# A change to a kernel

A Trainium2 kernel in Tile. Each change is traced through the code before it is run; then its result is given, and at the end why.

## The inputs

From the reference program:

~~~python
D_MODEL = 1024
BATCH = 1
SEQ = 512
DEPTH = 2
N_A_LAYERS = DEPTH // 2
N_B_LAYERS = DEPTH - N_A_LAYERS
N_DENSE_FFN = (DEPTH + 1) // 2
N_MOE_FFN = DEPTH // 2
S5_GROUP = 16
S5_GROUPS = D_MODEL // S5_GROUP
S5_STATE = 64
S5_DT_MIN = 1e-3
S5_DT_MAX = 1e-1
MLA_HEADS = 8
QK_NOPE = 128
QK_ROPE = 64
V_DIM = 128
Q_LORA = 256
KV_LORA = 128
ROPE_THETA = 10000.0
Q_BLOCK = 128
FFN_DIM = 2816
N_EXPERTS = 8
TOP_K = 2
EXPERT_DIM = 3584
ROUTE_BLOCK = 128
ALPHA = (2.0 * DEPTH) ** 0.25
BETA = (8.0 * DEPTH) ** -0.25
LN_EPS = 1e-5
RMS_EPS = 1e-6
kernel_name = 'yoco_s5_mla_moe_deepnorm'
~~~

The reference program's inputs, by name, type and shape:

~~~text
x: float32 [1, 512, 1024]
s5_lam_re: float32 [1, 64, 64]
s5_lam_im: float32 [1, 64, 64]
s5_log_step: float32 [1, 64]
s5_b_re: float32 [1, 64, 64, 16]
s5_b_im: float32 [1, 64, 64, 16]
s5_c_re: float32 [1, 64, 16, 64]
s5_c_im: float32 [1, 64, 16, 64]
s5_d: float32 [1, 1024]
s5_w_glu: float32 [1, 1024, 2048]
mla_q_w_a: float32 [1, 1024, 256]
mla_q_norm: float32 [1, 256]
mla_q_w_b: float32 [1, 256, 1536]
mla_o_w: float32 [1, 1024, 1024]
kv_w_a: float32 [1024, 192]
kv_norm: float32 [128]
kv_w_b: float32 [128, 2048]
ffn_w_in: float32 [1, 1024, 5632]
ffn_w_out: float32 [1, 2816, 1024]
moe_router: float32 [1, 1024, 8]
moe_w_in: float32 [1, 8, 1024, 7168]
moe_w_out: float32 [1, 8, 3584, 1024]
ln_g: float32 [2, 2, 1024]
ln_b: float32 [2, 2, 1024]
~~~

## The kernel

This version passes the check below. Parts that the changes do not touch are left out, as marked.

~~~python
import math
from contextlib import ExitStack
import concourse.bass as bass
import concourse.tile as tile
from concourse import mybir
F = mybir.dt.float32
R = mybir.dt.float32r
H = mybir.dt.float16
I32 = mybir.dt.int32
AF = mybir.ActivationFunctionType
OP = mybir.AluOpType
AX = mybir.AxisListType
D = 1024
KD = 8
SEQ = 512
TT = 4
G, NP, GC = 64, 64, 16
L = 8
NJ = SEQ // L
FFN = 2816
NF = FFN // 128
HEADS = 8
NE = 8
ED = 3584
CH = 256
NCH = ED // CH
CAPS = (168, 152, 144, 136, 132, 128, 124, 120)
PLAN = ((4,), (0, 7), (1, 6), (3,), (2, 5))
DUE = ((0, 7), (1, 6), (3, 2), (5,), ())
RANKS = [r for ph in PLAN for r in ph]
LAST = RANKS[-1]
TAIL = 10
WAIT = 4
LNE = 608
STEPS = [s.split() for s in "S0,m0 S1,Q0 m1,Q1,S2,m2 r0,e0 Q2,S3,m3 e1,Q3,,r2 n2 n3".split(",")]
MOE = [rc for ph in PLAN for rc in sorted(((r, c) for c in range(NCH) for r in ph),
       key=lambda rc: ((rc[1] + 0.5) * (1 - TAIL / NCH if ph == PLAN[-1] and rc[0] != LAST else 1), -rc[1]))]
ALPHA = math.sqrt(2.0)
NEG = -1.0e30
WS = 1024.0
XS = 16.0
HS = 16.0
GS = 16384.0
LNS = 608
RSQRT = 519526879.0
class Halves:
    def __init__(self, a, b):
        self.t = [a, b]
    def __getitem__(self, key):
        k = key[1]
        if isinstance(k, slice):
            return self.t[k.start // 4][(key[0], slice(k.start % 4, k.start % 4 + k.stop - k.start)) + key[2:]]
        return self.t[k // 4][(key[0], k % 4) + key[2:]]
class Stream:
    def __init__(self, k, chunks):
        self.k, self.chunks = k, chunks
        self.raw, self.out = {}, {}
        self.loaded = self.split = 0
    def load(self, upto, alloc=None):
        while self.loaded < min(upto, len(self.chunks)):
            i = self.loaded
            dst = alloc() if alloc else self.k.big.tile([128, 2048], F, name="raw", tag="r8", bufs=6)
            for ap, lo, hi, view in self.chunks[i]:
                d = dst[:, lo:hi]
                self.k.nc.sync.dma_start(view(d) if view else d, ap)
            self.raw[i] = dst
            self.loaded += 1
    def convert(self, upto, alloc=None, eng=None, scale=None):
        nc = self.k.nc
        eng = eng or nc.vector
        while self.split < min(upto, len(self.chunks)):
            i = self.split
            self.load(i + 1)
            n = max(c[2] for c in self.chunks[i])
            raw = self.raw.pop(i)[:, :n]
            if alloc:
                hi, lo = (t[:, :n] for t in alloc())
            else:
                w = self.k.wp.tile([128, 2, 2048], R, name="wf", tag="wf", bufs=2)
                hi, lo = w[:, 0, :n], w[:, 1, :n]
            parts = len(scale) if scale else 1
            for j in range(parts):
                c = slice(j * n // parts, (j + 1) * n // parts)
                if scale:
                    nc.scalar.activation(hi[:, c], raw[:, c], AF.Copy, scale=scale[j])
                    nc.vector.scalar_tensor_tensor(lo[:, c], raw[:, c], scale[j], hi[:, c].bitcast(F), op0=OP.mult,
                                                   op1=OP.subtract)
                else:
                    nc.scalar.activation(hi[:, c], raw[:, c], AF.Copy)
                    eng.tensor_sub(lo[:, c], raw[:, c], hi[:, c].bitcast(F))
            self.out[i] = (hi, lo)
            self.split += 1
    def get(self, i, ahead=True):
        self.convert(i + (2 if ahead else 1))
        self.load(i + (4 if ahead else 3))
        return self.out.pop(i)
class Kernel:
    def __init__(self, tc, A, out, dev=None):
        self.tc, self.nc, self.A, self.out = tc, tc.nc, A, out
        self.dev = dev or {}
        self.pools = []
    def pool(self, name, side, **kw):
        p = self.tc.alloc_tile_pool(name=name, bufs=1, side=side, **kw)
        self.pools.append(p)
        return p
    def close(self):
        for p in reversed(self.pools):
            if not p._released:
                p.release()
    def dump(self, name, ap):
        if name in self.dev.get("dump", {}):
            self.nc.sync.dma_start(self.dev["dump"][name], ap)
    def consts(self):
        nc = self.nc
        p = self.cp = self.pool("consts", "left")
        jp = p.tile([128, 128], I32, name="jp")
        nc.gpsimd.iota(jp, pattern=[[1, 128]], base=0, channel_multiplier=-1)
        self.ident = p.tile([128, 128], F, name="ident")
        nc.vector.tensor_scalar(self.ident, jp, 0.0, None, op0=OP.is_equal)
        self.identr = p.tile([128, 128], R, name="identr")
        nc.vector.tensor_scalar(self.identr, jp, 0.0, None, op0=OP.is_equal)
        self.identh = p.tile([128, 128], H, name="identh")
        nc.vector.tensor_scalar(self.identh, jp, 0.0, None, op0=OP.is_equal)
        self.maskr = p.tile([128, 128], R, name="maskr")
        nc.vector.tensor_scalar(self.maskr, jp, 0.0, NEG, op0=OP.is_gt, op1=OP.mult)
        self.before = p.tile([128, 128], H, name="before")
        nc.vector.tensor_scalar(self.before, jp, 0.0, None, op0=OP.is_gt)
        self.ones = p.tile([128, 128], H, name="ones")
        nc.vector.memset(self.ones, 1.0)
        self.sm = self.pool("small", "left")
    def small(self, shape, name, dtype=F, bufs=4):
        return self.sm.tile(shape, dtype, name=name, tag=name, bufs=bufs)
    def rsqrt(self, vs, mul, add):
        V = self.nc.vector
# ... lines 135 to 140 left out
        for _ in range(3):
            if n == 1:
                for v, h, y, t in w:
                    V.scalar_tensor_tensor(t, y, y, h, op0=OP.mult, op1=OP.mult)
            else:
                for v, h, y, t in w:
                    V.tensor_mul(t, y, y)
# ... lines 148 to 152 left out
    def load_gb(self, layer, which, eng=None):
        g = self.gbp.tile([128, 2, D], F, name="gb", tag="gb", bufs=1)
        for i, n in enumerate(("ln_g", "ln_b")):
            src = self.A[n][layer, which]
            (eng or self.nc.gpsimd).dma_start(g[:, i], bass.AP(tensor=src.tensor, offset=src.offset, ap=[[0, 128], [1, D]]))
        self.gb = g
        self.junk = self.gbp.tile([128, D], mybir.dt.bfloat16, name="junk", tag="junk", bufs=1)
    def ln(self, x, sums):
        m = self.ln_sq(x, sums)
        yield
        self.ln_norm([m])
        yield
        self.ln_gb(x)
        yield
    def ln_sq(self, x, sums):
        nc = self.nc
        V = nc.vector
        nm = self.small([128, 1], "ln_nm")
        if sums.shape[1] == 2:
            V.tensor_scalar(nm, sums[:, 0:1], sums[:, 1:2], -1.0 / D, op0=OP.add, op1=OP.mult)
        else:
            V.tensor_reduce(nm, sums, axis=AX.X, op=OP.add)
            V.tensor_scalar(nm, nm, -1.0 / D, None, op0=OP.mult)
        ss = self.small([128, 1], "ln_ss")
        nc.scalar.activation(self.junk, x, AF.Square, bias=nm, accum_out=ss)
        return x, nm, ss
    def ln_norm(self, ms):
        nc = self.nc
        rs = self.rsqrt([ss for _, _, ss in ms], 1.0 / D, 1e-5)
        nbs = [self.small([128, 1], "ln_nb") for _ in ms]
        for (x, nm, ss), r, nb in zip(ms, rs, nbs):
            nc.vector.tensor_mul(nb, nm, r)
        for (x, nm, ss), r, nb in zip(ms, rs, nbs):
            nc.scalar.activation(x, x, AF.Identity, scale=r, bias=nb)
    def ln_gb(self, x, cut=LNS):
        nc = self.nc
        g, b = self.gb[:x.shape[0], 0], self.gb[:x.shape[0], 1]
        for eng, c in ((nc.vector, slice(0, cut)), (nc.gpsimd, slice(cut, D)))[cut == 0:]:
            eng.tensor_mul(x[:, c], x[:, c], g[:, c])
            eng.tensor_add(x[:, c], x[:, c], b[:, c])
    def bank(self, name="ps"):
        return self.ps.tile([128, 512], F, name=name, tag="ps", bufs=8)
    def transpose_tt(self, src, tt):
        nc = self.nc
        for hf in range(2):
            p = self.bank()
            for i in range(4):
                k = hf * 4 + i
                nc.tensor.transpose(p[:, i * 128:(i + 1) * 128], src[:, k * 128:(k + 1) * 128], self.ident)
            pv = p.rearrange("p (k t) -> p k t", k=4)
            hi = self.xh[:, hf * 4:hf * 4 + 4, tt * 128:(tt + 1) * 128]
            nc.scalar.activation(hi, pv, AF.Copy)
            nc.vector.tensor_sub(self.xl[:, hf * 4:hf * 4 + 4, tt * 128:(tt + 1) * 128], pv, hi.bitcast(F))
    def warm(self, n):
        p = self.bank("warm").rearrange("p (a b) -> p a b", a=4)
        for _ in range(n):
            self.nc.tensor.matmul(p, self.identr, self.identr[:, None].to_broadcast([128, 4, 128]), start=True, stop=True)
    def mm3(self, out, lh, ll, rh, rl, first, last, **kw):
        mm = self.nc.tensor.matmul
        mm(out, lh, rh, start=first, stop=False, **kw)
        mm(out, lh, rl, start=False, stop=False, **kw)
        mm(out, ll, rh, start=False, stop=last, **kw)
    def glu_chunks(self):
        w = self.A["s5_w_glu"][0].rearrange("(k g r c) (v n) -> k r g c v n", k=4, r=2, c=GC, v=2)
        return [[(w[kp, r, :, :, v, q * 256:(q + 1) * 256], o + v * 256, o + (v + 1) * 256, None)
                 for kp in (k2, k2 + 1) for r in range(2) for v in range(2) for o in ((kp - k2) * 1024 + r * 512,)]
                for q in range(4) for k2 in (0, 2)]
    def glu_mms(self, acc, tt, kp, w):
        ts = slice(tt * 128, (tt + 1) * 128)
        for j in range(2):
            k = 2 * kp + j
            o = k % 4 * 512
            self.mm3(acc, self.xh[:, k, ts], self.xl[:, k, ts], w[0][:, o:o + 512], w[1][:, o:o + 512], k == 0, k == KD - 1)
    def glu_quarter(self, q, st, before=None):
        acc = [self.bank("glu") for _ in range(TT)]
        for kp in range(4):
            if kp % 2 == 0:
                w = st.get(2 * q + kp // 2, not before)
            if before:
                before(kp)
            for tt in range(TT):
                self.glu_mms(acc[tt], tt, kp, w)
                if kp == 3:
                    self.glu_evac(q, tt, acc[tt])
# ... lines 237 to 261 left out
    def glu_evac(self, q, tt, acc):
        nc = self.nc
        sg = self.tp.tile([128, 256], F, name="glu_s", tag="glu_s", bufs=2)
        nc.scalar.activation(sg, acc[:, 256:], AF.Sigmoid)
        nc.vector.tensor_mul(sg, acc[:, :256], sg)
        x = self.X[:, tt, q * 256:(q + 1) * 256]
        nc.vector.scalar_tensor_tensor(x, x, ALPHA, sg, op0=OP.mult, op1=OP.add, accum_out=self.lsum[:, tt, q:q + 1])
    def ffn_chunks(self):
        w = self.A["ffn_w_in"][0].rearrange("(k p) (v f) -> p k v f", p=128, v=2)
        c = []
        for f in range(NF):
            c.append([(w[:, :, v, f * 128:(f + 1) * 128], v * 1024, (v + 1) * 1024,
                       lambda d: d.rearrange("p (k f) -> p k f", k=KD)) for v in range(2)])
        w = self.A["ffn_w_out"][0].rearrange("(f p) d -> p f d", p=128)
        for f in range(0, NF, 2):
            c.append([(w[:, f:f + 2], 0, 2048, lambda d: d.rearrange("p (f d) -> p f d", f=2))])
        return c
    def ffn_in(self, st, first):
        for f in range(2):
            self.ffn_f(f, first[f], 0, 256)
            self.transpose_tt(self.X[:, 2 + f], 2 + f)
            st.convert(self.c_ffn + 3 + f)
        for f in range(2):
            self.ffn_f(f, first[f], 256, 512)
        first.clear()
        for f in range(2, NF):
            self.ffn_f(f, st.get(self.c_ffn + f), 0, 512)
    def ffn_f(self, f, w, t0, t1):
# ... lines 290 to 297 left out
        sg = self.tp.tile([128, 512], F, name="ffn_s", tag="ffn_s", bufs=2)[:, :n]
# ... lines 299 to 306 left out
    def slot(self, name, dtype=R, low=False):
        shape = [128, 4096 if dtype == H else 2048]
        if low:
            return self.sl.tile(shape, dtype, name=name, tag="s8", bufs=2)
        return self.sp.tile(shape, dtype, name=name, tag="s8", bufs=9)
    def pair(self):
        return self.slot("wh"), self.slot("wl")
# ... lines 314 to 327 left out
    def out_mms(self, acc, a, tt, w, first, last):
        ts = slice(tt * 128, (tt + 1) * 128)
        for k in range(2):
            for hf in range(2):
                s = slice(k * D + hf * 512, k * D + (hf + 1) * 512)
                self.mm3(acc[hf], a[0][:, k, ts], a[1][:, k, ts], w[0][:, s], w[1][:, s], first and k == 0, last and k == 1)
    def residual(self, tt, acc):
        sums = self.small([128, 2], "res_s")
        for hf in range(2):
            x = self.X[:, tt, hf * 512:(hf + 1) * 512]
            self.nc.vector.scalar_tensor_tensor(x, x, ALPHA, acc[hf], op0=OP.mult, op1=OP.add,
                                                accum_out=sums[:, hf:hf + 1])
        return self.ln(self.X[:, tt], sums)
    def mla_chunks(self):
        c = []
        wk = self.A["kv_w_a"].rearrange("(k p) n -> p k n", p=128)
        wq = self.A["mla_q_w_a"][0].rearrange("(k p) n -> p k n", p=128)
# ... lines 345 to 359 left out
    def mla_setup(self):
        nc = self.nc
        mp = self.mp = self.pool("mla", "left")
        self.cs = mp.tile([128, TT, 3, 32], F, name="cs")
        nc.sync.dma_start(self.cs, self.A["rope"].rearrange("(t p) v n -> p t v n", p=128))
        self.gq = mp.tile([128, 3], F, name="gq")
# ... lines 366 to 371 left out
        self.ch, self.cl = view(self.slot("ch")), view(self.slot("cl"))
        self.qa = [view(self.slot("qa")) for _ in range(2)]
        self.nt = self.slot("nt", F)
        self.rq = [self.slot("rq", F, low=True) for _ in range(2)]
    def mla_a(self, tt, wa):
# ... lines 377 to 379 left out
        for k in range(KD):
            for c0, c1, n, base in ((0, 192, 192, 0), (192, 448, 256, 768)):
                wh, wl = wa[k // 4]
                o = base + (k % 4) * n
                self.mm3(p[:, c0:c1], self.xh[:, k, ts], self.xl[:, k, ts], wh[:, o:o + n], wl[:, o:o + n],
                         k == 0 and c0 == 0, k == KD - 1, skip_group_check=True)
        b = tt % 2
        n4 = self.nt[:, b * 512:(b + 1) * 512]
# ... lines 388 to 390 left out
        nc.scalar.activation(self.junk[:, :256], p[:, 192:448], AF.Square, scale=1.0 / 16.0, accum_out=ss[:, 1:2])
        nc.scalar.activation(kr[:, 0], p[:, 128:192].rearrange("p (v n) -> p v n", v=2), AF.Copy)
        rs, = self.rsqrt([ss], 1.0, 1e-6)
        nc.vector.tensor_scalar(n4[:, 0:256], p[:, 192:448], rs[:, 1:2], None, op0=OP.mult)
        nc.vector.tensor_scalar(n4[:, 256:384], p[:, 0:128], rs[:, 0:1], None, op0=OP.mult)
        k2 = kr[:, 0]
        P = nc.gpsimd
        cos = self.cs[:, tt, 0, None, :].to_broadcast([128, 2, 32])
        sw = bass.AP(tensor=k2.tensor, offset=k2.offset + 32, ap=[k2.ap[0], [-32, 2], [1, 32]])
        P.tensor_mul(kr[:, 1], k2, cos)
# ... lines 401 to 405 left out
    def mla_a2(self, tt, n4):
        nc = self.nc
        ts = slice(tt * 128, (tt + 1) * 128)
        p = self.bank()
        for i in range(4):
            nc.tensor.transpose(p[:, i * 128:(i + 1) * 128], n4[:, i * 128:(i + 1) * 128], self.ident)
        pv = p.rearrange("p (k t) -> p k t", k=4)
        nc.scalar.activation(self.ch[:, :, ts], pv, AF.Copy)
        nc.vector.tensor_sub(self.cl[:, :, ts], pv, self.ch[:, :, ts].bitcast(F))
    def mla_rope_q(self, tt, w):
        nc = self.nc
# ... lines 417 to 419 left out
        for k in range(2):
            self.mm3(p, self.ch[:, k, ts], self.cl[:, k, ts], wh[:, k * 512:(k + 1) * 512],
                     wl[:, k * 512:(k + 1) * 512], k == 0, k == 1)
        r = self.rq[tt % 2]
        q4, t2 = (r[:, i * 512:(i + 1) * 512].rearrange("p (h v n) -> p h v n", h=HEADS, v=2) for i in range(2))
        qs = r[:, 1024:].rearrange("p (h v n) -> p h v n", h=HEADS, v=2)
        P = nc.gpsimd
        p4 = p.rearrange("p (h v n) -> p h v n", h=HEADS, v=2)
        cos = self.cs[:, tt, 0, None, :].to_broadcast([128, 2, 32])[:, None].to_broadcast([128, HEADS, 2, 32])
        sin = self.cs[:, tt, 1:3][:, None].to_broadcast([128, HEADS, 2, 32])
        sw = bass.AP(tensor=p4.tensor, offset=p4.offset + 32, ap=[p4.ap[0], [64, HEADS], [-32, 2], [1, 32]])
        nc.vector.tensor_mul(t2, sw, sin)
        nc.vector.tensor_mul(q4, p4, cos)
        P.tensor_add(q4, q4, t2)
        q3 = r[:, 0:512].rearrange("p (h n) -> p h n", h=HEADS)
        nc.scalar.activation(qs[:, :, 0].bitcast(R), q3, AF.Copy)
        P.tensor_sub(qs[:, :, 1], q3, qs[:, :, 0])
    def mla_rope_t(self, tt):
        nc = self.nc
        ts = slice(tt * 128, (tt + 1) * 128)
        for hf in range(2):
            pt = self.bank()
            for i in range(4):
                o = 1024 + (hf * 4 + i) * 128
                nc.tensor.transpose(pt[:, i * 128:(i + 1) * 128], self.rq[tt % 2][:, o:o + 128], self.ident)
            nc.scalar.activation(self.qa[hf][:, :, ts], pt.rearrange("p (h t) -> p h t", h=4), AF.Copy)
    def mla_v(self, hg, dst, w):
        nc = self.nc
        vh, vl = (d.rearrange("p (t n) -> p t n", t=TT) for d in dst)
        hs = slice(hg * 512, hg * 512 + 512)
        for tt in range(TT):
            ts = slice(tt * 128, (tt + 1) * 128)
            p = self.bank()
            self.mm3(p, self.ch[:, 2, ts], self.cl[:, 2, ts], w[0][:, hs], w[1][:, hs], True, True)
            nc.scalar.activation(vh[:, tt], p, AF.Copy)
            nc.vector.tensor_sub(vl[:, tt], p, vh[:, tt].bitcast(F))
        self.v[hg] = (vh, vl)
    def mla_qk(self, h, wq, wk):
        nc = self.nc
        out = self.slot("qk").rearrange("p (a t) -> p a t", a=4)
        p = [self.bank() for _ in range(2)]
        for k in range(2):
            s = slice(k * 1024 + h * 128, k * 1024 + (h + 1) * 128)
            self.mm3(p[0], wq[0][:, s], wq[1][:, s], self.ch[:, k], self.cl[:, k], k == 0, k == 1)
        s = slice(h * 128, h * 128 + 128)
        self.mm3(p[1], wk[0][:, s], wk[1][:, s], self.ch[:, 2], self.cl[:, 2], True, True)
        for i in range(2):
            nc.scalar.activation(out[:, 2 * i], p[i], AF.Copy)
            nc.vector.tensor_sub(out[:, 2 * i + 1], p[i], out[:, 2 * i].bitcast(F))
        return out
    def mla_scores(self, h, qb, qk):
        nc = self.nc
        n = (qb + 1) * 128
        qs = slice(qb * 128, n)
        p = self.bank()
        mm = nc.tensor.matmul
        qa = self.qa[h // 4][:, h % 4, qs]
        self.mm3(p[:, :n], qk[:, 0, qs], qk[:, 1, qs], qk[:, 2, :n], qk[:, 3, :n], True, False)
        mm(p[:, qs], self.identr, self.maskr, start=False, stop=False, skip_group_check=True)
        mm(p[:, :n], qa, self.ch[:, 3, :n], start=False, stop=False)
        mm(p[:, :n], qa, self.cl[:, 3, :n], start=False, stop=True)
        return p
    def mla_soft(self, qb, p):
        nc = self.nc
        n = (qb + 1) * 128
        nm = self.small([128, 1], "sm_m")
        nc.vector.tensor_reduce(nm, p[:, :n], axis=AX.X, op=OP.max, negate=True)
        yield True
        e = self.e[qb]
        s = self.small([128, 1], "sm_s")
        nc.scalar.activation(e, p[:, :n], AF.Exp, bias=nm, accum_out=s)
        yield True
        r = self.small([128, 1], "sm_r")
        nc.vector.reciprocal(r, s)
        if qb == 3:
            nc.scalar.activation(e, e, AF.Copy, scale=r)
        elif qb == 2:
            nc.vector.tensor_scalar(e, e, r, None, op0=OP.mult)
        else:
            nc.gpsimd.tensor_mul(e, e, r.to_broadcast([128, n]))
        yield False
    def mla_pt(self, qb):
        nc = self.nc
        p = self.bank()
        for kb in range(qb + 1):
            ks = slice(kb * 128, (kb + 1) * 128)
            nc.tensor.transpose(p[:, ks], self.e[qb][:, ks], self.ident)
        pv = p.rearrange("p (k t) -> p k t", k=4)[:, :qb + 1]
        ts = slice(qb * 128, (qb + 1) * 128)
        hi, lo = (t.rearrange("p (k t) -> p k t", k=4)[:, :qb + 1, ts] for t in self.pt)
        nc.scalar.activation(hi, pv, AF.Copy)
        return lambda: nc.vector.tensor_sub(lo, pv, hi.bitcast(F))
    def mla_pv(self, h):
        nc = self.nc
        vh, vl = self.v[h // 4]
        hs = slice((h % 4) * 128, (h % 4 + 1) * 128)
        ph, pl = (t.rearrange("p (k t) -> p k t", k=4) for t in self.pt)
        p = self.bank()
        mm = nc.tensor.matmul
        mm(p, vh[:, 0, hs], ph[:, 0], start=True, stop=False)
        for kb in range(1, 4):
            s = slice(kb * 128, 512)
            self.mm3(p[:, s], vh[:, kb, hs], vl[:, kb, hs], ph[:, kb, s], pl[:, kb, s], False, False,
                     skip_group_check=True)
        mm(p, vh[:, 0, hs], pl[:, 0], start=False, stop=False)
        mm(p, vl[:, 0, hs], ph[:, 0], start=False, stop=True)
        nc.scalar.activation(self.xh[:, h], p, AF.Copy)
        nc.vector.tensor_sub(self.xl[:, h], p, self.xh[:, h].bitcast(F))
    def mla(self, st):
        nc = self.nc
        c0 = self.c_mla
        X = self.X
        ln = []
        for tt, acc in enumerate(self.ffn_out(st)):
            ln.append(self.residual(tt, acc))
            next(ln[tt])
            if tt:
                next(ln[tt - 1])
            next(ln[tt])
            if tt in (0, 1):
                st.convert(c0 + 1 + tt, alloc=lambda: (self.slot("wah"), self.slot("wal")), eng=nc.gpsimd)
            if tt == 2:
                self.transpose_tt(X[:, 0], 0)
        self.tp.release()
        self.mla_setup()
        wa = [st.out.pop(c0 + i) for i in range(2)]
        self.transpose_tt(X[:, 1], 1)
        next(ln[3])
        self.load_gb(1, 0)
        n4 = {}
        def a(tt):
            n4[tt] = self.mla_a(tt, wa)
        def a2(tt):
            self.mla_a2(tt, n4.pop(tt))
        a(0)
        self.transpose_tt(X[:, 2], 2)
        a(1)
        st.convert(c0 + 3, scale=[self.gq[:, k:k + 1] for k in range(2)])
        wr = st.out.pop(c0 + 2)
        a2(0)
        self.transpose_tt(X[:, 3], 3)
# ... lines 561 to 565 left out
        self.dump("x2", X)
        st.convert(c0 + 4, scale=[self.gq[:, k:k + 1] for k in range(2)])
        wq = st.out.pop(c0 + 3)
        a2(2)
        self.mla_rope_q(1, wr)
        self.mla_rope_t(0)
        a2(3)
        self.nt = None
        st.load(c0 + 6)
        def halves(low):
            t = self.slot("wkv", low=low)
            return t[:, :1024], t[:, 1024:]
        skv = [self.gq[:, 2:3]]
        st.convert(c0 + 5, alloc=lambda: halves(False), scale=skv)
        st.convert(c0 + 6, alloc=lambda: halves(False), scale=skv)
        wk, wv = st.out.pop(c0 + 4), st.out.pop(c0 + 5)
        self.mla_rope_q(2, wr)
        self.mla_rope_t(1)
        self.mla_rope_q(3, wr)
        del wr
        qk = self.mla_qk(0, wq, wk)
        self.mla_rope_t(2)
        self.xh.t[1] = self.xl.t[1] = None
        self.v = {}
        self.mla_v(0, [self.big.tile([128, 2048], R, name="v0", tag="r8", bufs=6) for _ in range(2)], wv)
        self.mla_v(1, [self.slot("v1") for _ in range(2)], wv)
        del wv
        self.mla_rope_t(3)
        self.rq = None
        self.pt = [self.slot("pt", low=True) for _ in range(2)]
        ep = self.pool("softmax", "left")
        self.e = [ep.tile([128, (qb + 1) * 128], F, name=f"e{qb}") for qb in range(TT)]
        st.load(c0 + 8)
        soft = []
        for h in range(HEADS + 1):
            if h == HEADS:
                wq = wk = qk = self.qa = self.ch = self.cl = None
            for qb in range(TT):
                if h:
                    low = self.mla_pt(qb)
                soft = [m for m in soft if next(m)]
                if h:
                    low()
                if h < HEADS:
                    soft.append(self.mla_soft(qb, self.mla_scores(h, qb, qk)))
                    next(soft[-1])
            if h + 1 < HEADS:
                qk = self.mla_qk(h + 1, wq, wk)
            if h == 5:
                self.v[0] = None
                self.s5_xt(1)
            if h:
                self.mla_pv(h - 1)
            if h == 1:
                st.convert(c0 + 7)
                st.load(c0 + 9)
            if h == HEADS - 2:
                wq = wk = None
                st.convert(c0 + 8)
                st.load(c0 + 10)
            if h == HEADS - 1:
                st.convert(c0 + 9, alloc=lambda: (self.slot("wo"), self.slot("wo")))
        st.convert(c0 + 10, alloc=lambda: (self.slot("wo"), self.slot("wo")))
        self.v = self.pt = None
        ep.release()
        wo = [st.out.pop(c0 + 6 + i) for i in range(4)]
        self.route_setup()
        self.lg = None
        for tt in range(TT):
            if tt == 2:
                self.route_t(0)
            if tt == 3:
# ... lines 638 to 640 left out
            for c in range(4):
                self.out_mms(acc, (self.xh[:, 2 * c:2 * c + 2], self.xl[:, 2 * c:2 * c + 2]), tt, wo[c], c == 0, c == 3)
            ln = self.residual(tt, acc)
            next(ln)
            if tt == 3:
                self.route_t(2)
                self.route_l(1)
            list(ln)
            if tt < 3:
                self.route_x(tt)
        wo.clear()
        self.route_l(2)
        self.route_t(3)
# ... lines 654 to 656 left out
    def route_setup(self):
        nc = self.nc
        self.wr = self.mp.tile([128, KD, NE], F, name="wr")
        nc.sync.dma_start(self.wr, self.A["moe_router"][0].rearrange("(k p) e -> p k e", p=128))
        self.xfh, self.xfl = (self.slot(n, H, low=True).rearrange("p (t d) -> p t d", t=TT) for n in ("xfh", "xfl"))
        self.x3t = self.slot("x3t", F).rearrange("p (b k t) -> p b k t", b=2, k=KD)
    def route_t(self, tt):
        nc = self.nc
        x = self.X[:, tt]
        xt = self.x3t[:, tt % 2]
        for hf in range(2):
# ... lines 668 to 672 left out
            if hf:
                nc.scalar.activation(xt[:, 4:8], pv, AF.Copy)
            else:
                nc.vector.tensor_copy(xt[:, 0:4], pv)
    def route_l(self, tt):
        nc = self.nc
        if self.lg is None:
            self.lg = self.bank("lg")
        lg = self.lg
        xt = self.x3t[:, tt % 2]
        for k in range(KD):
            nc.tensor.matmul(lg[:, tt * NE:(tt + 1) * NE], xt[:, k], self.wr[:, k], start=k == 0, stop=k == KD - 1)
    def route_x(self, tt):
        nc = self.nc
        x = self.X[:, tt]
        nc.scalar.activation(self.xfh[:, tt], x, AF.Copy, scale=XS)
        nc.vector.scalar_tensor_tensor(self.xfl[:, tt], x, XS, self.xfh[:, tt], op0=OP.mult, op1=OP.subtract)
    def route(self, lg):
        nc = self.nc
        p = self.rp
        V = nc.vector
        bc = lambda a, s: a.to_broadcast(s)
        self.iof = p.tile([128, 256], F, name="iof")
        nc.gpsimd.iota(self.iof, pattern=[[1, 256]], base=0, channel_multiplier=0,
                       allow_small_or_imprecise_dtypes=True)
        self.capb = p.tile([128, NE], F, name="capb")
# ... lines 699 to 701 left out
        def t3(name):
            return p.tile(s3, F, name=name)
        def t2(name, n=TT):
            return p.tile([128, n], F, name=name)
        ev = self.iof[:, :NE]
        em = p.tile([128, NE], F, name="em")
# ... lines 708 to 712 left out
        M = p.tile(s3, H, name="M")
# ... lines 714 to 718 left out
        mc = p.tile([128, TT + 1, NE], H, name="mc")
# ... lines 720 to 732 left out
        gt = p.tile(s88, F, name="gt")
# ... lines 734 to 736 left out
        rh = p.tile(s88, F, name="rh")
        V.tensor_tensor(rh, bc(rk[:, None, :], s88), bc(ev[:, :, None], s88), op=OP.is_equal)
        tmp = p.tile(s88, F, name="tmp88")
# ... lines 740 to 742 left out
        self.order = p.tile([128, NE], I32, name="order")
# ... lines 744 to 746 left out
        self.pr = p.tile([128, TT, NE], F, name="pr")
        s4 = [128, TT, NE, NE]
        t4 = p.tile(s4, F, name="t4")
# ... lines 750 to 752 left out
        def keep():
            V.tensor_copy(cnt, pc[:, :NE])
        def late():
            tmp2 = p.tile(s88, F, name="tmp88b")
# ... lines 757 to 770 left out
            self.empty = p.tile([128, CAPS[LAST]], H, name="empty")
# ... lines 772 to 774 left out
            self.at = p.tile([128, 2 * NE], I32, name="at")
            self.gs = p.tile([128, 2 * NE], F, name="gs")
# ... lines 777 to 809 left out
            aux = self.aux = p.tile([128, TT, NE, 5], H, name="aux")
# ... lines 811 to 821 left out
            free = p.tile([128, 2], F, name="free")
# ... lines 823 to 828 left out
    def where(self, r):
        nc = self.nc
        V = nc.vector
        cap = CAPS[r]
        sel = self.hp.tile([128, TT, max(CAPS)], H, name="selw", tag="selw", bufs=1)
# ... lines 834 to 836 left out
        wt = self.hp.tile([128, 3], F, name="wt", tag="wt", bufs=2)
# ... lines 838 to 849 left out
        yield
    def one_hot(self, eng, r, tt, sel):
        cap = CAPS[r]
        eng.tensor_scalar(sel[:, tt, :cap], self.iof[:, 1:cap + 1], self.pr[:, tt, r:r + 1], None, op0=OP.is_equal)
        if r == LAST:
            self.nc.vector.scalar_tensor_tensor(sel[:, tt, :cap], self.empty, self.first[:, tt:tt + 1], sel[:, tt, :cap],
                                                op0=OP.mult, op1=OP.add)
    def dispatch(self, r, share=False):
        nc = self.nc
        cap = CAPS[r]
        sel = self.hp.tile([128, TT, max(CAPS)], H, name="sel", tag="sel", bufs=2)
# ... lines 861 to 863 left out
        t = self.xep.tile([128, 2 * KD * max(CAPS)], H, name="xe", tag="xe", bufs=4)[:, :2 * KD * cap]
# ... lines 865 to 882 left out
    def gbank(self):
        return self.pg.tile([128, 512], F, name="gu", tag="gu", bufs=3)
    def moe_load(self, upto):
        nc = self.nc
        wi = self.A["moe_w_in"][0].rearrange("e (k p) (v f) -> p e k v f", p=128, v=2)
        wo = self.A["moe_w_out"][0].rearrange("e (f p) d -> p e f d", p=128)
        while self.nload < min(upto, 3 * NE * NCH):
# ... lines 890 to 892 left out
            t = self.big.tile([128, 2048], F, name="mraw", tag="r8", bufs=6)
# ... lines 894 to 901 left out
    def moe_conv(self, i, part):
# ... lines 903 to 905 left out
        raw = self.mraw.pop((i, part))
        if part == 0:
            w = self.wp.tile([128, 2, 2, KD * CH], H, name="wi", tag="wf", bufs=2)
            w = [w[:, 0], w[:, 1]]
            w += [self.op.tile([128, 2 * D], H, name=n, tag=n, bufs=3) for n in ("woh", "wol")]
            self.mw[i] = w
        wih, wil, woh, wol = self.mw[i]
        hi, lo = (wih[:, part], wil[:, part]) if part < 2 else (woh, wol)
        nc.scalar.activation(hi, raw, AF.Copy, scale=WS)
        self.mlo.append((3 * i + part, lo, raw, hi))
    def moe_lo(self):
        if self.mlo:
            n, lo, raw, hi = self.mlo.pop(0)
            self.nc.vector.scalar_tensor_tensor(lo, raw, WS, hi, op0=OP.mult, op1=OP.subtract)
            self.moe_load(n + 7)
    def moe_in(self, i, ft):
# ... lines 922 to 932 left out
        sg = self.hp.tile([128, max(CAPS)], F, name="hs", tag="hs", bufs=3)[:, :cap]
        h = self.hp.tile([128, max(CAPS)], F, name="hf", tag="hf", bufs=3)[:, :cap]
        nc.scalar.activation(sg, p[:, :cap], AF.Silu, scale=1.0 / (WS * XS))
        nc.vector.scalar_tensor_tensor(h, p[:, cap:2 * cap], HS / (WS * XS), sg, op0=OP.mult, op1=OP.mult)
        hh = self.hp.tile([128, max(CAPS)], H, name="hh", tag="hh", bufs=5)[:, :cap]
        hl = self.hp.tile([128, max(CAPS)], H, name="hl", tag="hl", bufs=5)[:, :cap]
# ... lines 939 to 941 left out
    def moe_out(self, i):
# ... lines 943 to 946 left out
        if c == 0:
            n = 2 if direct else 3
            self.y[r] = self.py.tile([128, n, 512], F, name=f"y{n}", tag=f"y{n}", bufs=1)
# ... lines 950 to 963 left out
    def moe_add(self, r, s0, yr):
        n = min(128, CAPS[r] - s0)
        j = 2 * r + (s0 > 0)
        self.nc.gpsimd.indirect_dma_start(out=self.XD, out_offset=bass.IndirectOffsetOnAxis(ap=self.at[:n, j:j + 1], axis=0),
                                          in_=yr[:n], in_offset=None, compute_op=OP.add)
    def moe_y(self, r):
# ... lines 970 to 972 left out
        if cap <= 128:
            yr = self.hp.tile([128, D], F, name="yr", tag="yr", bufs=2)
# ... lines 975 to 979 left out
        ys = self.hp.tile([128, 3, 512], F, name="ys", tag="ys", bufs=1)
# ... lines 981 to 984 left out
    def moe_rows(self, r):
# ... lines 986 to 988 left out
        for s0 in range(0, cap, 128):
            n = min(128, cap - s0)
            yr = self.hp.tile([128, D], F, name="yr", tag="yr", bufs=2)
# ... lines 992 to 1001 left out
    def moe_sum(self):
        nc = self.nc
        V = nc.vector
# ... lines 1005 to 1009 left out
        v = self.va = self.xep.tile([128, KD * max(CAPS)], F, name="va", tag="xe", bufs=4)[:cap, :D]
# ... lines 1011 to 1013 left out
        sums, nm, ss, nb, sc = (self.hp.tile([128, TT], F, name="sum_" + n) for n in "abcde")
        self.sums = ss
        for _ in range(WAIT):
            yield
        def norm(tt, cut):
            if cut:
                nc.scalar.activation(acc[tt], acc[tt], AF.Identity, scale=sc[:, tt:tt + 1], bias=nb[:, tt:tt + 1])
            else:
                nc.gpsimd.tensor_scalar(acc[tt], acc[tt], sc[:, tt:tt + 1], nb[:, tt:tt + 1], op0=OP.mult, op1=OP.add)
        def end(tt, cut):
            self.ln_gb(acc[tt], cut)
            nc.sync.dma_start(self.out[0, tt * 128:(tt + 1) * 128], acc[tt])
        def first(tt):
            nc.scalar.activation(self.junk, acc[tt], AF.Identity, accum_out=sums[:, tt:tt + 1])
        def mean(tt):
            nc.gpsimd.tensor_scalar(nm[:, tt:tt + 1], sums[:, tt:tt + 1], -ALPHA / D, None, op0=OP.mult)
        def second(tt):
            nc.scalar.activation(self.junk, acc[tt], AF.Square, scale=ALPHA, bias=nm[:, tt:tt + 1],
                                 accum_out=ss[:, tt:tt + 1])
        def root(t0):
            c = slice(t0, t0 + 2)
            rs, = self.rsqrt([ss[:, c]], 1.0 / D, 1e-5)
            V.tensor_mul(nb[:, c], nm[:, c], rs)
            V.tensor_scalar(sc[:, c], rs, ALPHA, None, op0=OP.mult)
        def early(tt):
            norm(tt, 0)
            end(tt, 0)
# ... lines 1041 to 1069 left out
        at = [0] * len(PLAN)
# ... lines 1071 to 1119 left out
    def finish(self):
        nc = self.nc
        V = nc.vector
        p = self.hp
        cap = CAPS[LAST]
        bad = p.tile([128, TT + 2], H, name="bad")
# ... lines 1126 to 1140 left out
        def check(c, ss):
            n = ss.shape[0]
            ok = self.small([128, TT], "ok")[:n, :ss.shape[1]]
            V.tensor_scalar(ok, ss, 3.0e38, None, op0=OP.is_lt)
            V.tensor_scalar(bad[:n, c], ok, -1.0, 1.0, op0=OP.mult, op1=OP.add)
# ... lines 1146 to 1150 left out
        nb = p.tile([128, 1], F, name="nb")
        V.tensor_reduce(nb, ps[:, :TT + 2], axis=AX.X, op=OP.add)
        flag = self.rp.tile([128, 1], I32, name="flag")
        V.tensor_scalar(flag, nb, 0.0, None, op0=OP.is_gt)
        return flag
    def general(self, flag):
        nc, tc = self.nc, self.tc
        V = nc.vector
        reg = nc.values_load(flag[0:1, 0:1], min_val=0, max_val=1,
                             skip_runtime_bounds_check_because="the result of a comparison")
        with tc.If(reg > 0):
            p = self.pool("general", "right")
            ps = self.pool("general_ps", None, space=bass.MemoryType.PSUM)
            xt = p.tile([128, KD, 512], F, name="gxt")
            acc = p.tile([128, TT, D], F, name="gacc")
            for tt in range(TT):
                for k in range(KD):
                    b = ps.tile([128, 512], F, name="gp", tag="gp", bufs=6)
# ... lines 1169 to 1171 left out
            for e in range(NE):
                wi = self.A["moe_w_in"][0, e].rearrange("(k p) (v f) -> p k v f", p=128, v=2)
                wo = self.A["moe_w_out"][0, e].rearrange("(f p) d -> p f d", p=128)
                with tc.For_i(0, ED // 128, 1) as f:
                    w = p.tile([128, KD, 2, 128], F, name="gw", tag="gw", bufs=1)
                    for v in range(2):
                        nc.sync.dma_start(w[:, :, v], wi[:, :, v, bass.ds(f * 128, 128)])
                    w2 = p.tile([128, D], F, name="gw2", tag="gw2", bufs=1)
                    nc.sync.dma_start(w2, wo[:, bass.ds(f, 1)].rearrange("p o d -> p (o d)"))
                    b = [ps.tile([128, 512], F, name="gp", tag="gp", bufs=6) for _ in range(2)]
# ... lines 1182 to 1184 left out
                    h = p.tile([128, 512], F, name="gh", tag="gh", bufs=1)
                    nc.scalar.activation(h, b[0], AF.Silu)
                    V.tensor_mul(h, b[1], h)
                    for tt in range(TT):
                        for hf in range(2):
                            y = ps.tile([128, 512], F, name="gp", tag="gp", bufs=6)
# ... lines 1191 to 1201 left out
    def s5_loads(self):
        nc = self.nc
        A = self.A
        p = self.r2
        self.b = p.tile([128, 2, 32, GC], F, name="b")
        self.prm_in = p.tile([96, 128], F, name="prm_in")
        self.ls = p.tile([96, 2], F, name="ls")
# ... lines 1209 to 1212 left out
        self.d8 = p.tile([8, 128], F, name="s5_d8")
# ... lines 1214 to 1216 left out
        self.bz = self.big.tile([128, 2 * 16 * 64 + GC], F, name="s5_bz", tag="r8", bufs=6)
        nc.gpsimd.memset(self.bz, 0.0)
        self.cin = self.big.tile([128, 2048], F, name="cin", tag="r8", bufs=6).rearrange(
# ... lines 1220 to 1226 left out
        for q in range(2):
            t = self.wp.tile([128, 4096], F, name="xj", tag="wf", bufs=2)[:NJ].rearrange("j (t d) -> j t d", t=L)
# ... lines 1229 to 1231 left out
    def s5_tile(self, name, shape=(128, 32), dtype=F):
        return self.r2.tile(list(shape), dtype, name="s5_" + name)
    def s5_params(self):
        nc = self.nc
        V = nc.vector
        T = self.s5_tile
        MAGIC = 12582912.0
# ... lines 1239 to 1280 left out
        P = self.pw = self.r1.tile([128, 3, 4, 32], F, name="s5_pw")
# ... lines 1282 to 1310 left out
        self.bb = self.r3.tile([128, 2, 32, GC], F, name="s5_bb")
        self.cmul(V, self.bb, self.b, f, 0, 32)
    def s5_phases(self, mag):
        P = self.nc.gpsimd
        t = self.s5_tile("pt", (128, 2, 32))
        c = self.wp2 = self.s5_tile("wp", (128, 9, 4, 32))
# ... lines 1317 to 1337 left out
    def s5_decay(self):
        self.dec = self.big.tile([128, 32, NJ], F, name="dec", tag="r8", bufs=6)
        self.nc.scalar.activation(self.dec, self.m8[:, :, None].to_broadcast([128, 32, NJ]), AF.Copy)
        self.nc.vector.memset(self.dec[:, :, 0:1], 0.0)
    def s5_e(self, eng, h):
        E = self.big.tile([128, 2, 16, NJ], F, name="s5_E", tag="r8", bufs=6)
        eng.memset(E[:, 0, :, 0:1], 1.0)
        eng.memset(E[:, 1, :, 0:1], 0.0)
        for i in range(6):
            n = 1 << i
            self.cmul(eng, E[:, :, :, n:2 * n], E[:, :, :, 0:n], self.wp2[:, 3 + i, :, h * 16:h * 16 + 16], 0, 16)
        return E
    def cmul(self, eng, dst, x, cf, g0, g1, conj=False):
# ... lines 1351 to 1355 left out
        for g in range(g0, g1, step):
            s = slice(g, g + step)
            sh = [128, 2, step, n]
            t = self.r3.tile([128, 2, 512], F, name=nm, tag=nm, bufs=1)[:, :, :step * n]
# ... lines 1360 to 1365 left out
    def swap(x):
        return bass.AP(tensor=x.tensor, offset=x.offset + x.ap[1][0], ap=[x.ap[0], [-x.ap[1][0], 2]] + list(x.ap[2:]))
    def s5_u(self):
        nc = self.nc
        xg = self.big.tile([128, 2048], F, name="s5_xg", tag="r8", bufs=6)[:NJ]
        xg = xg.rearrange("j (v g t c) -> j v g t c", v=2, t=L, c=GC)
        def copy(b):
            nc.scalar.activation(xg[:, b % 2], self.xj[b // 4][:, :, b % 4 * 128:(b % 4 + 1) * 128].rearrange(
                "j t (g c) -> j g t c", c=GC), AF.Copy)
            if b % 4 == 3:
                self.xj[b // 4] = None
            return xg[:, b % 2]
# ... lines 1378 to 1386 left out
    def s5_a(self, eng, h):
        A = self.wp.tile([128, 2, 16, L * GC], F, name="s5_A", tag="wf", bufs=2)
        at = lambda t0, t1: A[:, :, :, t0 * GC:t1 * GC]
        hs = slice(h * 16, h * 16 + 16)
        pw = lambda i: self.pw[:, i, :, hs]
        self.cmul(eng, at(7, 8), self.bb[:, :, hs], pw(0), 0, 16)
        self.cmul(eng, at(6, 7), at(7, 8), pw(0), 0, 16)
        self.cmul(eng, at(4, 6), at(6, 8), pw(1), 0, 16)
        self.cmul(eng, at(0, 4), at(4, 8), pw(2), 0, 16)
        return A
    def s5_in(self, h, A, E):
        nc = self.nc
        V = nc.vector
        S = self.S
        V.memset(S[:, :, h * 16:h * 16 + 16, 0:1], 0.0)
        def trans(b, hh):
            p = self.bank()
            at = self.r3.tile([128, 2, 2, 128], F, name="s5_at", tag="s5_at", bufs=2)
            for i in range(2):
                for part in range(2):
                    o = (2 * i + part) * 128
                    nc.tensor.transpose(p[:, o:o + 128], A[:, part, b * 4 + hh * 2 + i], self.ident)
            nc.scalar.activation(at.rearrange("p i a s -> p (i a s)"), p, AF.Copy)
            return at
# ... lines 1411 to 1428 left out
    def turn(self, dst, x, E, back):
        V = self.nc.vector
        sh = list(x.shape)
        t = self.r3.tile([128, 2, 4 * NJ], F, name="s5_ctv", tag="s5_ctv", bufs=1)[:, :, :4 * NJ]
        t = t.rearrange("p a (g n) -> p a g n", g=4)[:, :, :, :sh[3]]
        V.tensor_mul(t, self.swap(x), E[:, 1, None].to_broadcast(sh))
        V.tensor_mul(dst, x, E[:, 0, None].to_broadcast(sh))
        for part in range(2):
            op = V.tensor_add if back == (part == 0) else V.tensor_sub
            op(dst[:, part], dst[:, part], t[:, part])
    def s5_scan(self, h, E):
        V = self.nc.vector
        hs = slice(h * 16, h * 16 + 16)
        dec = self.dec[:, hs].rearrange("p g j -> p (g j)")
        for part in range(2):
            s = self.S[:, part, hs].rearrange("p g j -> p (g j)")
            V.tensor_tensor_scan(s, dec, s, 0.0, op0=OP.mult, op1=OP.add)
        for b in range(4):
            s = self.S[:, :, h * 16 + b * 4:h * 16 + b * 4 + 4, 1:NJ]
            self.turn(s, s, E[:, :, b * 4:b * 4 + 4, 1:NJ], False)
    def s5_c(self):
        nc = self.nc
        for part in range(2):
            for hf in range(2):
# ... lines 1453 to 1457 left out
                for par in range(2):
                    rows = slice(par * 64, par * 64 + 64)
                    nc.scalar.activation(self.O[rows, part, hf * 16:hf * 16 + 16, 0:GC], pv[rows, :, par], AF.Copy,
                                         scale=-1.0 if part else 1.0)
    def s5_o(self, eng, h):
        hs = slice(h * 16, h * 16 + 16)
        ot = lambda l0, l1: self.O[:, :, hs, l0 * GC:l1 * GC]
        for i, n in enumerate((1, 2, 4)):
            self.cmul(eng, ot(n, 2 * n), ot(0, n), self.pw[:, i, :, hs], 0, 16, conj=True)
    def s5_dd(self):
        V = self.nc.vector
        p = self.r2
        eye = p.tile([128, 2 * GC], F, name="s5_eye")
        V.tensor_reduce(eye, self.ident.rearrange("p (q c) -> p c q", q=4), axis=AX.X, op=OP.add)
        dr = p.tile([8, 2, 4, 2, GC], F, name="s5_dr")
# ... lines 1473 to 1477 left out
        self.dd = self.r3.tile([128, 2, 8, 2 * GC], F, name="s5_dd")
# ... lines 1479 to 1481 left out
    def s5_bz(self, h):
        hs = slice(h * 16, h * 16 + 16)
        for par in range(2):
            rows = slice(par * 64, par * 64 + 64)
            self.nc.scalar.activation(self.bz[rows, GC:].rearrange("p (a g s c) -> p a g s c", a=2, s=4, c=GC)[:, :, :, 2 * par],
                                      self.bb[rows, :, hs], AF.Copy)
    def s5_t(self, h):
        self.T[h] = self.r1.tile([128, 32, 128], F, name="s5_T", tag="s5_T", bufs=1)
        return self.T[h]
    def s5_k(self, h):
        nc = self.nc
        mm = nc.tensor.matmul
        T = self.T[h]
        K = self.big.tile([128, 2, 4, 128], F, name="s5_K", tag="r8", bufs=6)
        for v in range(2):
            b = self.bank()
            for k in range(4):
# ... lines 1499 to 1501 left out
                O = [self.O[:, :, h * 16 + pr] for pr in prs]
# ... lines 1503 to 1519 left out
    def s5_y(self, dp):
        nc = self.nc
        mm = nc.tensor.matmul
        y = self.r1.tile([128, L, 2, 4, GC], F, name="s5_y", tag="s5_y", bufs=2)
        T = self.T[dp // 2]
# ... lines 1525 to 1541 left out
    def s5_xt(self, h):
        for x, n in ((self.xh, "xh"), (self.xl, "xl")):
            x.t[h] = self.big.tile([128, 4, 512], R, name=n, tag="r8", bufs=6)
    def s5_act(self, dp):
        nc = self.nc
        y = self.ydt.pop(dp)
        for t0 in (0, 4):
            p = self.bank()
            for t in range(4):
                nc.tensor.transpose(p[:, t * 128:(t + 1) * 128], y[:, t0 + t].rearrange("j i q c -> j (i q c)"), self.ident)
            pv = p.rearrange("p (t r j) -> p r t j", t=4, r=2)
            hi, lo = (x[:, 2 * dp:2 * dp + 2].rearrange("p r (j t) -> p r t j", t=L)[:, :, t0:t0 + 4]
                      for x in (self.xh, self.xl))
            nc.scalar.activation(hi, pv, AF.Copy)
            nc.vector.tensor_sub(lo, pv, hi.bitcast(F))
    def run(self):
# ... lines 1558 to 1561 left out
        self.XD = dram.tile([SEQ + 128, D], F, name="XD")
        psA = self.ps = self.pool("psA", None, space=bass.MemoryType.PSUM)
        self.wp = self.pool("w", "right")
        self.big = self.pool("big", "left")
        if phases != "moe":
            V = nc.vector
            self.r1 = self.pool("s5_1", "right")
            self.U = self.r1.tile([128, G, NJ], F, name="s5_U")
            self.S = self.r1.tile([128, 2, 32, NJ], F, name="s5_S")
            self.O = self.r1.tile([128, 2, 32, L * GC], F, name="s5_O")
# ... lines 1572 to 1580 left out
            E = [self.s5_e(nc.gpsimd, h) for h in range(2)]
# ... lines 1582 to 1615 left out
            E = self.dec = None
# ... lines 1617 to 1619 left out
            self.X = self.pool("x", "left").tile([128, TT, D], F, name="X")
# ... lines 1621 to 1624 left out
            def before(kp):
                if kp == 2:
                    self.s5_y(2)
                    self.s5_y(3)
                    self.s5_act(2)
                    self.s5_act(3)
                if kp == 3:
                    st.convert(3)
# ... lines 1633 to 1640 left out
            def ahead(kp):
                if kp == 2:
                    st.load(10, lambda: self.slot("raw", F))
                    st.convert(8, alloc=self.pair)
# ... lines 1645 to 1653 left out
        else:
            self.X = self.pool("x", "left").tile([128, TT, D], F, name="X")
# ... lines 1656 to 1680 left out
        self.py = self.pool("psY", None, space=bass.MemoryType.PSUM)
# ... lines 1682 to 1695 left out
def body(tc, A, out, dev=None):
    with tc.manual_schedule():
        Kernel(tc, A, out, dev).run()
_INS = ['x', 's5_lam_re', 's5_lam_im', 's5_log_step', 's5_b_re', 's5_b_im', 's5_c_re', 's5_c_im',
        's5_d', 's5_w_glu', 'mla_q_w_a', 'mla_q_norm', 'mla_q_w_b', 'mla_o_w', 'kv_w_a', 'kv_norm', 'kv_w_b',
        'ffn_w_in', 'ffn_w_out', 'moe_router', 'moe_w_in', 'moe_w_out', 'ln_g', 'ln_b']
_OUTS = [((1, 512, 1024), 'float32')]
def rope_table():
    import numpy as np
    inv = np.float32(10000.0) ** (-np.arange(0, 64, 2, dtype=np.float32) / np.float32(64))
    ang = np.arange(SEQ, dtype=np.float32)[:, None] * inv[None, :]
    return np.stack([np.cos(ang), -np.sin(ang), np.sin(ang)], axis=1).astype(np.float32)
def kernel(**inputs):
# ... lines 1709 to 1714 left out
    aps = {n: nc.dram_tensor(f"in_{n}_dram", a.shape, mybir.dt.from_np(a.dtype), kind="ExternalInput").ap()
           for n, a in arrays.items()}
    outs = [nc.dram_tensor(f"out_{i}_dram", s, mybir.dt.from_np(_np.dtype(d)), kind="ExternalOutput").ap()
# ... lines 1718 to 1723 left out
~~~

## The check

Each version is built for the chip and then run in the instruction-level simulator with its race detector on. The run must end, and the outputs must be finite and agree with the reference within bounds. A version can fail by a data race, a semaphore race, a deadlock, NaN or inf, wrong values, a read of memory that it has not written, or a refusal by the build. The simulator fills memory that was never written with NaN and refuses most reads of bytes that still belong to an earlier tile. Tile gives a tile its slot at its first write; tiles of one tag take their slots in the order in which the code first writes them, while other ready work may be reordered; a deadlock over slots is found when the kernel is built.

## Change 1, to the kernel above

~~~diff
--- before.py
+++ after.py
@@ -90,6 +90,15 @@
                     eng.tensor_sub(lo[:, c], raw[:, c], hi[:, c].bitcast(F))
             self.out[i] = (hi, lo)
             self.split += 1
+    def quarters(self, i, hi, lo, eng):
+        raw = self.raw.pop(i)
+        for j in range(4):
+            c = slice(j * 512, (j + 1) * 512)
+            self.k.nc.scalar.activation(hi[:, c], raw[:, c], AF.Copy)
+            eng.tensor_sub(lo[:, c], raw[:, c], hi[:, c].bitcast(F))
+            if j == 3:
+                self.out[i] = (hi, lo)
+            yield
     def get(self, i, ahead=True):
         self.convert(i + (2 if ahead else 1))
         self.load(i + (4 if ahead else 3))
@@ -491,12 +500,14 @@
         yield True
         r = self.small([128, 1], "sm_r")
         nc.vector.reciprocal(r, s)
-        if qb == 3:
+        if qb == 0:
+            nc.gpsimd.tensor_mul(e, e, r.to_broadcast([128, n]))
+        elif qb == 1:
             nc.scalar.activation(e, e, AF.Copy, scale=r)
         elif qb == 2:
             nc.vector.tensor_scalar(e, e, r, None, op0=OP.mult)
-        else:
-            nc.gpsimd.tensor_mul(e, e, r.to_broadcast([128, n]))
+        elif qb == 3:
+            nc.vector.tensor_scalar(e, e, r, None, op0=OP.mult)
         yield False
     def mla_pt(self, qb):
         nc = self.nc
@@ -597,35 +608,46 @@
         self.e = [ep.tile([128, (qb + 1) * 128], F, name=f"e{qb}") for qb in range(TT)]
         st.load(c0 + 8)
         soft = []
+        conv = []
+        def wf():
+            w = self.wp.tile([128, 2, 2048], R, name="wf", tag="wf", bufs=2)
+            return w[:, 0], w[:, 1]
         for h in range(HEADS + 1):
             if h == HEADS:
-                wq = wk = qk = self.qa = self.ch = self.cl = None
+                qk = self.qa = self.ch = self.cl = None
+                conv.append(st.quarters(c0 + 9, self.slot("wo"), self.slot("wo"), nc.gpsimd))
+            if h == 1:
+                conv.append(st.quarters(c0 + 6, *wf(), nc.gpsimd))
+            if h == 2:
+                st.load(c0 + 9)
+            if h == 5:
+                self.v[0] = None
+                self.s5_xt(1)
+            if h == HEADS - 1:
+                wq = wk = None
+                conv.append(st.quarters(c0 + 7, *wf(), nc.gpsimd))
+                conv.append(st.quarters(c0 + 8, self.slot("wo"), self.slot("wo"), nc.vector))
             for qb in range(TT):
+                if h < HEADS:
+                    p = self.mla_scores(h, qb, qk)
                 if h:
                     low = self.mla_pt(qb)
                 soft = [m for m in soft if next(m)]
                 if h:
                     low()
                 if h < HEADS:
-                    soft.append(self.mla_soft(qb, self.mla_scores(h, qb, qk)))
+                    soft.append(self.mla_soft(qb, p))
                     next(soft[-1])
+                if conv and next(conv[0], True):
+                    conv.pop(0)
             if h + 1 < HEADS:
                 qk = self.mla_qk(h + 1, wq, wk)
-            if h == 5:
-                self.v[0] = None
-                self.s5_xt(1)
             if h:
                 self.mla_pv(h - 1)
-            if h == 1:
-                st.convert(c0 + 7)
-                st.load(c0 + 9)
-            if h == HEADS - 2:
-                wq = wk = None
-                st.convert(c0 + 8)
+            if h == HEADS - 1:
                 st.load(c0 + 10)
-            if h == HEADS - 1:
-                st.convert(c0 + 9, alloc=lambda: (self.slot("wo"), self.slot("wo")))
-        st.convert(c0 + 10, alloc=lambda: (self.slot("wo"), self.slot("wo")))
+        for g in conv:
+            list(g)
         self.v = self.pt = None
         ep.release()
         wo = [st.out.pop(c0 + 6 + i) for i in range(4)]
~~~

### Trace

1. Diff, in order.
 - `Stream.quarters`: a new generator that pops one raw tile (tag `r8`), converts it in four 512-column pieces with ScalarE and `eng`, and files `out[i]` at j == 3.
 - `mla_soft`: the engine that normalises `e` changes. qb 0 stays on GpSimd, qb 1 goes to ScalarE, qb 2 stays on VectorE and qb 3 goes to VectorE.
 - `mla`, set-up: new `conv` list and new `wf()` (tag `wf`, 2 slots).
 - `mla`, head of the h loop: generators for chunks c0+6 to c0+9, `st.load(c0 + 9)`, `s5_xt(1)` and the clearing of `wq`, `wk` are placed here.
 - `mla`, qb loop: `mla_scores` moves ahead of `mla_pt`, and one `next` on `conv[0]` follows each step.
 - `mla`, tail: the old `convert` calls go, `st.load(c0 + 10)` comes at the end of h = 7, and leftover generators are drained.

2. Do the four generators cover the chunks that `wo` pops? Removed `convert(c0 + 7)` converted up to index c0+6, because the bound is exclusive; the others gave c0+7, c0+8 and c0+9. The generators name exactly these, and `wo` pops `c0 + 6 + i` for i = 0..3. `out_mms` slices columns up to k*D + 1024 = 2048 with k = 1, and the four quarters cover 0:512 through 1536:2048. The count matches.

3. Generator trips. A bare `yield` gives None, so `next(conv[0], True)` pops only on the fifth call.
 - h = 1: the four steps do the quarters of c0+6, and `out[c0+6]` is filed at qb 3. At h = 2, qb 0 it is popped.
 - h = 3 to 6: `conv` is empty and `if conv` guards it.
 - h = 7: c0+7 and c0+8 are queued, and the four steps finish c0+7.
 - h = 8: c0+9 is appended; qb 0 pops c0+7, and qb 1, 2 and 3 do three quarters of c0+8.
 - `for g in conv: list(g)` does the last quarter of c0+8 and all of c0+9, before `wo` is built. All four outputs exist.

4. Is each raw tile present at its pop? `self.raw.pop(i)` runs at the first `next`. `st.load(c0 + 8)` ahead of the loop brings c0+6 and c0+7. The load at h = 2 brings c0+8, first read at h = 8, qb 1. The load at the end of h = 7 brings c0+9, first read in the drain. `st.split` stays behind, but no printed later line of `mla` converts from this stream. Every read has an earlier DMA, and Tile generates the semaphore wait.

5. Tag `r8`, six slots. Live at h = 2: xh half 0, xl half 0, two `v0`, raw c0+6 and raw c0+7, which is six. Can the DMA into raw c0+8 get a slot? It needs that of c0+6. The four ScalarE copies and four GpSimd subtractions of c0+6 are all issued during h = 1, none depends on c0+8, and all can run. The suspended generator still holds its local `raw` until h = 2, qb 0, so the Python name outlives the load call.
 Release in Tile depends on the accessors of a tile, and these are complete without the waiting DMA. If release instead followed the Python name in strict program order, it would sit behind the load; no printed line establishes that. The DMA is on the SP queue, while the conversions use ScalarE and GpSimd, so no dependency cycle appears here.

6. The same at the end of h = 7. Live: four xh/xl halves, raw c0+7 and raw c0+8. Raw c0+9 needs the slot of c0+7, whose four quarters were issued in h = 7. Its accessors do not wait on c0+9 either. This repeats step 5, with the same reservation about when the name goes.

7. Halves 1 of xh and xl: `self.v[0] = None` now precedes the qb loop of h = 5. `mla_pv(3)`, the last reader of `v[0]`, ran at the end of h = 4; `mla_pv(4)` at h = 5 uses `v[1]`. The new halves are first written there, after raw c0+8 in tag order, and take the two `v0` slots.

8. Tag `wf`: `wr` and `wq` held both slots. `wr` is last read before the loop, so c0+6 at h = 1 takes that one. `wq` is last read by `mla_qk(7)` at h = 6, and is cleared at h = 7 before `wf()` for c0+7.
 Tag `s8` of `sp`, nine slots: at h = 7 `ch`, `cl`, two `qa`, two `v1` and one `qk` are seven, and the two `wo` of c0+8 make nine. At h = 8 `qk`, `qa`, `ch` and `cl` are no longer read, which frees five, ample for c0+9. The allocation of `wa` and other tiles in left-out lines is unchanged by the diff.

9. Softmax order. `mla_soft(qb)` does the max at its own step, Exp one step later and the scaling two steps later. For qb 3 of head h: max at (h, 3), Exp at (h+1, 0), scaling at (h+1, 1), and `mla_pt(3)` at (h+1, 3). For qb 2: scaling at (h+1, 0), read at (h+1, 2). For qb 0, Exp of head h at (h, 1) overwrites `e[0]` after `mla_pt(0)` at (h, 0) has read the previous head. At h = 8 the pending entries finish by qb 1. No value moves to another head.

10. Moving `mla_scores` forward: does it read something not ready? It reads `qk` of head h, built at the end of h-1, and `qa`, `ch`, `cl`, which are cleared only at h = 8 where no score is made.
 PSUM banks of tag `ps`, eight slots: up to three score banks, plus the bank held by `low` and the new `mla_pt` bank, make five. `mla_qk` with two banks finds two scores and one `low`, also five. The local `p` may keep one score bank after the loop; with two accumulators, `lg`, one transpose bank and the `low` bank that is six by the printed lines. The accumulator allocation for the output phase is left out.

11. Operand rules. The new ScalarE Copy takes a [128,1] scale from SBUF, a per-partition operand that the Trainium skill's page "ScalarE: Activation LUTs" describes. VectorE `tensor_scalar` for qb 3 is the qb 2 form with n = 512. GpSimd in `quarters` reads `raw` and `hi` and writes `lo`, all in SBUF, so the PSUM ban in "PSUM — Partial Sum Buffer" is respected. `hi` has dtype R and is read through `bitcast(F)`; both are 4 bytes wide. The score and transpose banks are distinct tiles.

12. Weighing. The arithmetic, indices and order of producers close. The riskiest new access is the DMA into raw c0+8 at h = 2, made while the generator still names raw c0+6; the line that closes it is the last `eng.tensor_sub(lo[:, c], raw[:, c], hi[:, c].bitcast(F))` of c0+6, issued in h = 1 and independent of that DMA. The remaining doubt is a slot deadlock at build, should release follow the Python name strictly. The forecast is a pass, with moderate confidence.

Verdict before the run: it passes the check (chance of passing: 62 in 100).

### Result

The version passed the check.

## Why change 1 passed

A near version deadlocked:

~~~text
DeadlockException: Deadlock detected!
Tile xl_5396 (needed by I-5515, InstTensorTensor from kernel.py::536) is waiting for a slot of tag 'r8' of pool 'big' (bufs=6); all of that tag's slots are held by raw_4949, wo_5397, wo_5398, xh_5395, xh_962, xl_963.
If the tiles on a line above must be live at the same time, raise bufs= for their tag or give some of them another tag.
  line 1737, in kernel: with tile.TileContext(nc) as tc:
~~~

From that version to this one:

~~~diff
--- before.py
+++ after.py
@@ -501,10 +501,12 @@
         r = self.small([128, 1], "sm_r")
         nc.vector.reciprocal(r, s)
-        if qb == 3:
+        if qb == 0:
+            nc.gpsimd.tensor_mul(e, e, r.to_broadcast([128, n]))
+        elif qb == 1:
             nc.scalar.activation(e, e, AF.Copy, scale=r)
         elif qb == 2:
             nc.vector.tensor_scalar(e, e, r, None, op0=OP.mult)
-        else:
-            nc.gpsimd.tensor_mul(e, e, r.to_broadcast([128, n]))
+        elif qb == 3:
+            nc.vector.tensor_scalar(e, e, r, None, op0=OP.mult)
         yield False
     def mla_pt(self, qb):
@@ -613,18 +615,20 @@
         for h in range(HEADS + 1):
             if h == HEADS:
-                wq = wk = qk = self.qa = self.ch = self.cl = None
+                qk = self.qa = self.ch = self.cl = None
                 conv.append(st.quarters(c0 + 9, self.slot("wo"), self.slot("wo"), nc.gpsimd))
             if h == 1:
                 conv.append(st.quarters(c0 + 6, *wf(), nc.gpsimd))
+            if h == 2:
                 st.load(c0 + 9)
             if h == 5:
                 self.v[0] = None
                 self.s5_xt(1)
-                conv.append(st.quarters(c0 + 7, *[self.big.tile([128, 2048], R, name="wo", tag="r8", bufs=6)
-                                                  for _ in range(2)], nc.gpsimd))
             if h == HEADS - 1:
                 wq = wk = None
-                conv.append(st.quarters(c0 + 8, *wf(), nc.gpsimd))
+                conv.append(st.quarters(c0 + 7, *wf(), nc.gpsimd))
+                conv.append(st.quarters(c0 + 8, self.slot("wo"), self.slot("wo"), nc.vector))
             for qb in range(TT):
+                if h < HEADS:
+                    p = self.mla_scores(h, qb, qk)
                 if h:
                     low = self.mla_pt(qb)
@@ -633,5 +637,5 @@
                     low()
                 if h < HEADS:
-                    soft.append(self.mla_soft(qb, self.mla_scores(h, qb, qk)))
+                    soft.append(self.mla_soft(qb, p))
                     next(soft[-1])
                 if conv and next(conv[0], True):
@@ -641,5 +645,5 @@
             if h:
                 self.mla_pv(h - 1)
-            if h == HEADS - 2:
+            if h == HEADS - 1:
                 st.load(c0 + 10)
         for g in conv:
~~~

The place where the two versions part is `self.s5_xt(1)` at h = 5. Tag `r8` then holds xh and xl half 0, raw c0+7, raw c0+8, and the two `v0` slots just given up: six of six. The new halves need exactly two, and the `v0` pair, last read by `mla_pv(3)` at h = 4, supplies them. It holds because the outputs of c0+7 and c0+8 are elsewhere: `*wf()` for c0+7 at h = 7, and `self.slot("wo"), self.slot("wo")` in pool `sp` for c0+8.

The near version put c0+7's pair into `r8` at h = 5. Its quarters run in the qb loop, before `mla_pv(4)`, so `wo_5397` and `wo_5398` likely took the `v0` slots. Raw c0+7 then ended and `xh_5395` took its slot. `xl_5396` found none: the halves 0, both `wo`, `xh_5395` and `raw_4949` (likely c0+8) hold six, and it would be the seventh. Raw c0+8 is read only at h = 7, into a `wf` slot that `wq` keeps until the matmuls of `mla_qk(7)`. In the order of the code those come after `mla_pt(2)` of h = 6, whose `e[2]` waits for a VectorE reciprocal and scaling that the code issues after the blocked `tensor_sub`. If TensorE and VectorE keep the order of the code, that closes the cycle. The rule, live tiles of a tag must not exceed `bufs`, is in the message.

On a chip. No chip run of this version is shown, and a pass in the simulator leaves that open.

The trace in hindsight. The forecast was right. Step 7 decided it: the new halves "take the two `v0` slots"; with both halves 0, raw c0+7 and raw c0+8 that makes six. It did not add up this sum, and step 12 ranked the raw c0+8 DMA as riskiest, while the near version failed at h = 5; at h = 2 and at the end of h = 7 the tag is full too. No step's conclusion proves false here. Step 8's nine is a safe overcount: the `wo` pair of c0+8 is first written at h = 8, qb 1, after the last code that reads `ch`, `cl`, `qa` and `qk`. The pass settles the doubt of steps 5, 6 and 12: a generator still naming `raw` caused no slot deadlock. It also settles, for this build, step 8's left-out lines (the allocation of `wa` itself is printed) and step 10's left-out accumulator allocation, which rested on unseen lines.

To carry over. When conversions are spread over a loop, count the live tiles of each tag at every first write, raw tiles still waiting for conversion included, and see whether a blocked write stands ahead of what would free the slot.
